# A change to a kernel

A Trainium2 kernel in Tile. Each change is traced through the code before it is run; then its result is given, and at the end why.

## The inputs

From the reference program:

~~~python
D_MODEL = 1024
BATCH = 1
SEQ = 256
DEPTH = 2
GRID_W = 64
CTX_LEN = 256
NA_HEADS = 8
NA_HEAD_DIM = 64
NA_KH = 8
NA_KW = 16
NA_W = NA_HEADS * NA_HEAD_DIM
MLA_HEADS = 8
MLA_NOPE = 64
MLA_ROPE = 32
MLA_V = 64
MLA_Q_LORA = 256
MLA_KV_LORA = 128
MLA_OUT_W = MLA_HEADS * MLA_V
ROPE_THETA = 10000.0
Q_BLOCK = 128
MIX_W = NA_W + MLA_OUT_W
IN_COLS = 3 * NA_W + MLA_Q_LORA + MLA_KV_LORA + MLA_ROPE
SPLITS = [NA_W, 2 * NA_W, 3 * NA_W, 3 * NA_W + MLA_Q_LORA, 3 * NA_W + MLA_Q_LORA + MLA_KV_LORA]
POOL_WINDOWS = (2, 4, 8, 16)
POOL_GROUPS = len(POOL_WINDOWS)
POOL_GROUP = D_MODEL // POOL_GROUPS
FFN_DIM = 2816
N_EXPERTS = 8
TOP_K = 2
EXPERT_DIM = 3584
N_ATTN_LAYERS = (DEPTH + 1) // 2
N_POOL_LAYERS = DEPTH // 2
DEEPNORM_ALPHA = (2 * DEPTH) ** 0.25
DEEPNORM_BETA = (8 * DEPTH) ** -0.25
LN_EPS = 1e-5
RMS_EPS = 1e-6
kernel_name = 'hybrid_na_mla_pool_moe_trunk'
_drawn_inputs = setup_inputs
def setup_inputs(seed: int = 0) -> dict:
    key = jax.random.key(seed)
    ks = iter(jax.random.split(key, 40))
    def nrm(shape, scale):
        return jax.random.normal(next(ks), shape, jnp.float32) * scale
    D = D_MODEL
    beta = DEEPNORM_BETA
    return {
        'x': nrm((BATCH, SEQ, D), 1.0),
        'c': nrm((BATCH, D), 1.0),
        'ctx': nrm((BATCH, CTX_LEN, D), 1.0),
        'c_ctx': nrm((D,), 1.0),
        'mod_w': nrm((DEPTH, D, 6 * D), D ** -0.5),
        'mod_b': nrm((DEPTH, 6 * D), 0.02),
        'ln1_g': 1.0 + nrm((DEPTH, D), 0.02),
        'ln1_b': nrm((DEPTH, D), 0.02),
        'ln2_g': 1.0 + nrm((DEPTH, D), 0.02),
        'ln2_b': nrm((DEPTH, D), 0.02),
        'attn_w_in': nrm((N_ATTN_LAYERS, D, IN_COLS), D ** -0.5),
        'na_rel_bias': nrm((N_ATTN_LAYERS, NA_HEADS, 2 * NA_KH - 1, 2 * NA_KW - 1), 0.5),
        'mla_q_norm': 1.0 + nrm((N_ATTN_LAYERS, MLA_Q_LORA), 0.02),
        'mla_w_q_up': nrm((N_ATTN_LAYERS, MLA_Q_LORA, MLA_HEADS * (MLA_NOPE + MLA_ROPE)), MLA_Q_LORA ** -0.5),
        'mla_kv_norm': 1.0 + nrm((N_ATTN_LAYERS, MLA_KV_LORA), 0.02),
        'mla_w_kv_up': nrm((N_ATTN_LAYERS, MLA_KV_LORA, MLA_HEADS * (MLA_NOPE + MLA_V)), MLA_KV_LORA ** -0.5),
        'attn_w_out': nrm((N_ATTN_LAYERS, MIX_W, D), MIX_W ** -0.5 * beta),
        'ffn_w_gate': nrm((N_ATTN_LAYERS, D, FFN_DIM), D ** -0.5),
        'ffn_w_up': nrm((N_ATTN_LAYERS, D, FFN_DIM), D ** -0.5),
        'ffn_w_down': nrm((N_ATTN_LAYERS, FFN_DIM, D), FFN_DIM ** -0.5 * beta),
        'pool_w': nrm((N_POOL_LAYERS, POOL_GROUPS, POOL_GROUP, POOL_GROUP), POOL_GROUP ** -0.5 * beta),
        'pool_scale': 1.0 + nrm((N_POOL_LAYERS, D), 0.02),
        'moe_router': nrm((N_POOL_LAYERS, D, N_EXPERTS), D ** -0.5),
        'moe_w_gate': nrm((N_POOL_LAYERS, N_EXPERTS, D, EXPERT_DIM), D ** -0.5),
        'moe_w_up': nrm((N_POOL_LAYERS, N_EXPERTS, D, EXPERT_DIM), D ** -0.5),
        'moe_w_down': nrm((N_POOL_LAYERS, N_EXPERTS, EXPERT_DIM, D), EXPERT_DIM ** -0.5 * beta),
    }
def setup_inputs(seed=0):
    import zlib
    import numpy as np
    out = dict(_drawn_inputs(seed))
    spreads = {}
    factors = {'na_rel_bias': 4.786, 'mla_q_norm': 8.0, 'mla_kv_norm': 8.0, 'pool_scale': 23.898}
    for name, (base, spread) in spreads.items():
        noise = np.random.default_rng([zlib.crc32(name.encode()), seed]).standard_normal(out[name].shape)
        drawn = base * np.exp(spread * noise) if base else spread * noise
        out[name] = __import__('jax').numpy.asarray(drawn.astype(out[name].dtype))
    for name, factor in factors.items():
        out[name] = (out[name] * factor).astype(out[name].dtype)
    return out
~~~

## The kernel

This version passes the check below. Parts that the changes do not touch are left out, as marked.

~~~python
from contextlib import ExitStack
import numpy as np
import concourse.bass as bass
import concourse.tile as tile
from concourse import mybir
F32 = mybir.dt.float32
F32R = mybir.dt.float32r
I32 = mybir.dt.int32
AF = mybir.ActivationFunctionType
OP = mybir.AluOpType
AX = mybir.AxisListType
PSUM = bass.MemoryType.PSUM
SP = mybir.EngineType.SP
PE = mybir.EngineType.PE
P = 128
D = 1024
KB = D // P
S = 256
# ... lines 19 to 78 left out
        self.tiles, self.m = tiles, m
# ... lines 80 to 83 left out
class Trunk:
    def __init__(self, tc, I, out, dbg=None):
        self.tc, self.nc, self.I, self.out, self.dbg = tc, tc.nc, I, out, dbg or {}
# ... lines 87 to 90 left out
        return self.psp.tile([P, 512], F32, name=name, bufs=1 if name == "o" else 3)
    def acc(self):
        return self.psa.tile([P, 512], F32, name="acc")
# ... lines 94 to 97 left out
        return pool.tile([P, 2048], F32, name="wt")
# ... lines 99 to 106 left out
    def rsqrt(self, v, n):
# ... lines 108 to 112 left out
        V.tensor_scalar(y.bitcast(I32), i, -1.0, float(0x5f3759df), op0=OP.mult, op1=OP.add)
        for _ in range(3):
            V.tensor_mul(t, y, y)
            V.scalar_tensor_tensor(t, t, -0.5, v, op0=OP.mult, op1=OP.mult)
            V.scalar_tensor_tensor(y, t, 1.5, y, op0=OP.add, op1=OP.mult)
        return y
    def split(self, hi, lo, src, eng=None):
        nc = self.nc
        nc.scalar.copy(hi, src)
        return (eng or nc.vector).tensor_sub(lo, src, hi.bitcast(F32))
    def mm3(self, out, lh, ll, rh, rl, start, stop):
        nc = self.nc
        nc.tensor.matmul(out, lh, rh, start=start, stop=False, skip_group_check=True)
        nc.tensor.matmul(out, lh, rl, start=False, stop=False, skip_group_check=True)
        return nc.tensor.matmul(out, ll, rh, start=False, stop=stop, skip_group_check=True)
    def transposes(self, dst, srcs, copy, pool=None):
        nc = self.nc
        t = (pool or self.ps)()
        for j, s in enumerate(srcs):
            nc.tensor.transpose(t[0:s.shape[1], j * P:(j + 1) * P], s, self.ident)
        copy(dst, t)
    def new_stats(self):
        return self.sm.tile([P, NT, 2], F32, name="bmv")
    def rstd(self, mv):
# ... lines 137 to 141 left out
        V.scalar_tensor_tensor(nb, mv[:, :, 0], -1.0, r, op0=OP.mult, op1=OP.mult)
# ... lines 143 to 150 left out
    def build(self):
        tc, nc, I = self.tc, self.nc, self.I
        with ExitStack() as st:
# ... lines 154 to 167 left out
            self.ident = cst[:, C_ID:C_ID + P]
# ... lines 169 to 176 left out
    def columns(self, dst, vecs):
        n = dst.shape[1]
        row = self.const.tile([n, P], F32, name=f"row{n}")
        at = 0
# ... lines 181 to 185 left out
        self.nc.tensor.transpose(t[:, 0:n], row, self.ident[0:n, 0:n])
        self.nc.vector.tensor_copy(dst, t[:, 0:n])
    def vectors(self):
        nc, I = self.nc, self.I
# ... lines 190 to 199 left out
        nc, I = self.nc, self.I
# ... lines 201 to 211 left out
    def mod_tile(self, w):
# ... lines 213 to 215 left out
        raw = self.mp.tile([P, 512], F32, name="raw")
        nc.scalar.copy(raw, t)
        return raw
    def mod_sums(self, t, w):
        for k in range(8):
            q = k % 4
            self.nc.tensor.matmul(t[q * 32:q * 32 + 32], self.cS[:, k], w[k], start=(k < 4), stop=(k >= 4),
                                  skip_group_check=True)
    def mod_cols(self, raw, dst, bias):
        nc = self.nc
        t = self.ps()
        for j in range(4):
            nc.tensor.matmul(t[:, 2 * j:2 * j + 2], raw[:, j * P:(j + 1) * P], self.cst[:, C_SELT:C_SELT + 2],
                             start=(j == 0), stop=True, skip_group_check=True)
        nc.vector.tensor_add(dst, t[:, 0:8].rearrange("p (j v) -> p j v", v=2), bias[:, :, None].to_broadcast([P, 4, 2]))
    def mod_issue(self, layer, n, finish, pool=None, on_pe=False):
        nc, I = self.nc, self.I
# ... lines 233 to 236 left out
        acc = None if on_pe else self.mp.tile([P, 512], F32, name="raw")
        job = self.mod_parts(w, mb, acc, finish)
# ... lines 239 to 242 left out
    def mod_parts(self, w, mb, acc, finish):
        nc = self.nc
        if acc is None:
            t = self.ps()
            self.mod_sums(t, w)
            acc = self.mp.tile([P, 512], F32, name="raw")
            nc.vector.tensor_add(acc, t, mb)
            yield
            finish(acc, None, self.four)
            return
        for k in range(8):
            nc.vector.scalar_tensor_tensor(acc, w[k], self.ccol[:, k:k + 1], mb if k == 0 else acc, op0=OP.mult, op1=OP.add)
            if k % 2:
                yield
        finish(acc, self.mod_bank, self.ones)
# ... lines 258 to 266 left out
    def sum_rows(self, dst):
        def finish(acc, bank, rows):
            nc = self.nc
            t = self.ps(bank)
            nc.tensor.matmul(t, rows, acc, start=True, stop=True)
            nc.scalar.copy(dst, t)
        return finish
    def sum_cols(self, dst):
        def finish(acc, bank, rows):
            nc = self.nc
            t = self.ps(bank)
            for j in range(4):
                nc.tensor.matmul(t[:, j:j + 1], acc[:, j * P:(j + 1) * P], rows[:, 0:1], start=(j == 0), stop=True,
                                 skip_group_check=True)
            nc.vector.tensor_copy(dst, t[:, 0:4])
        return finish
    def layer0_attention(self):
        tc, nc, I = self.tc, self.nc, self.I
# ... lines 285 to 287 left out
        with ExitStack() as st:
# ... lines 289 to 307 left out
            def turn_x(x, c0, k2s, copy):
                for k2 in k2s:
                    self.transposes(xT[:, 2 * k2:2 * k2 + 2, c0:c0 + S], [x[:, tt, (2 * k2 + u) * P:(2 * k2 + u + 1) * P] for u in range(2) for tt in range(2)],
                                    lambda d, t: copy(d, t.rearrange("p (u q) -> p u q", u=2)))
            turn_x(xl, 0, range(4), nc.scalar.copy)
# ... lines 313 to 321 left out
            def modulated(half):
                for k in range(half * 4, half * 4 + 4):
                    h = tmp.tile([P, 512], F32, name="sc", bufs=4)
                    nc.vector.tensor_scalar(h[:, 0:S], xT[:, k, 0:S], mcol[:, 1, k, 0:1], mcol[:, 0, k, 0:1], op0=OP.mult, op1=OP.add)
# ... lines 326 to 351 left out
            outs = [(tt, self.acc(), 0 if tt < 2 else 256) for tt in range(4)]
# ... lines 353 to 362 left out
            for tt, t, c0 in outs:
                nc.scalar.copy(lat[:, tt, c0:416], t[:, c0:416])
# ... lines 365 to 368 left out
            junk = tmp.tile([P, S], F32, name="sc", bufs=4)
# ... lines 370 to 373 left out
            nc.vector.tensor_scalar(ss[:, 0:2], ss[:, 0:2], 1.0 / 256, RMS_EPS, op0=OP.mult, op1=OP.add)
            nc.vector.tensor_scalar(ss[:, 2:6], ss[:, 2:6], 1.0 / 128, RMS_EPS, op0=OP.mult, op1=OP.add)
            rs = self.rsqrt(ss, 6)
            for tt in range(4):
                if tt < 2:
                    nc.vector.tensor_scalar(lat[:, tt, 0:256], lat[:, tt, 0:256], rs[:, tt:tt + 1], None, op0=OP.mult)
                nc.vector.tensor_scalar(lat[:, tt, 256:384], lat[:, tt, 256:384], rs[:, 2 + tt:3 + tt], None, op0=OP.mult)
# ... lines 381 to 404 left out
            qcT = ap.tile([P, 2, S], F32, name="qcT")
            kvT = ap.tile([P, 512], F32, name="kvT")
            KT = ap.tile([96, 8, 512], F32, name="t16")
            QT = ap.tile([96, 8, S], F32, name="o8")
            def latents():
                for b in range(2):
                    self.transposes(qcT[:, b], [lat[:, tt, b * P:(b + 1) * P] for tt in range(2)],
                                    lambda d, t: nc.vector.tensor_scalar(d, t[:, 0:S], self.vcol[:, 48 + b:49 + b], None, op0=OP.mult))
                self.transposes(kvT, [lat[:, tt, 256:384] for tt in range(4)],
                                lambda d, t: nc.vector.tensor_scalar(d, t, self.vcol[:, 50:51], None, op0=OP.mult))
            def latent_keys():
                krT = tmp.tile([32, 512], F32, name="sc", bufs=4)
                self.transposes(krT, [lat[:, tt, 384:416] for tt in range(4)], lambda d, t: nc.vector.tensor_copy(d, t[0:32]))
                for h in range(8):
                    nc.gpsimd.tensor_copy(KT[64:96, h], krT)
                for h2 in range(4):
                    t = self.ps()
                    for u in range(2):
                        nc.tensor.matmul(t[u * 64:u * 64 + 64], wkv[:, 2 * h2 + u, 0:64], kvT, start=True, stop=True,
                                         skip_group_check=True)
                    for u in range(2):
                        nc.scalar.copy(KT[0:64, 2 * h2 + u], t[u * 64:u * 64 + 64])
            qn2 = ap.tile([P, 2048], F32, name="va")
            def latent_queries(tt):
                qn = qn2[:, tt * 1024:tt * 1024 + 768].rearrange("p (h f) -> p h f", f=96)
                for g in range(2):
                    t = self.ps()
                    for b in range(2):
                        nc.tensor.matmul(t[:, 0:384], qcT[:, b, tt * P:(tt + 1) * P], wq[:, b, g * 384:(g + 1) * 384],
                                         start=(b == 0), stop=(b == 1))
                    nc.scalar.copy(qn[:, g * 4:g * 4 + 4], t[:, 0:384].rearrange("p (h f) -> p h f", f=96))
                rope(qn[:, :, 64:96], tt, 8)
                return qn
            def turn_queries(qn, tt):
                for g in range(2):
                    self.transposes(QT[:, g * 4:g * 4 + 4, tt * P:(tt + 1) * P], [qn[:, g * 4 + j] for j in range(4)],
                                    lambda d, t: nc.scalar.copy(d, t[0:96].rearrange("p (h q) -> p h q", h=4)))
            qaT = ap.tile([P, 4, S], F32, name="qaT")
            kaT = ap.tile([P, 4, 512], F32, name="kaT")
            for j in range(4):
                t = self.ps()
                transposed(w, j, t, S)
                nc.vector.tensor_scalar(qaT[:, j], t[:, 0:S], 0.125, None, op0=OP.mult)
                if j == 0:
                    next_mod()
                if j == 2:
                    latents()
            w = wn
            wv = self.stream_rows(w_in[:, :, 1024:1536])
            next_mod()
            qns = []
            for j in range(4):
                t = self.ps()
                transposed(w, j, t, 512)
                nc.scalar.copy(kaT[:, j], t)
                if j < 2:
                    qns.append(latent_queries(j))
                if j == 1:
                    latent_keys()
                    next_mod()
                if j > 1:
                    turn_queries(qns[j - 2], j - 2)
            rb = I["na_rel_bias"]
            brev = [self.stream_slot()[:, 0:1536] for _ in range(2)]
            for rr in range(2):
                for h in range(8):
                    nc.sync.dma_start(brev[h // 4][rr * 64:rr * 64 + 64, (h % 4) * 384:(h % 4 + 1) * 384].rearrange("p (a b) -> p a b", a=6),
                                      bass.AP(tensor=rb.tensor, offset=rb.offset + h * 465 + (5 - rr) * 31 - 48,
                                              ap=[[1, 64], [31, 6], [1, 64]]))
            next_mod()
            va = ap.tile([P, 4, 512], F32, name="va")
            bias = ap.tile([P, 3200], F32, name="lw")[:, 0:3072].rearrange("p (h a b) -> p h a b", h=8, a=6)
            mask = self.cst[:, C_MASK:C_MASK + 64]
            bflat = bias.rearrange("p h a b -> p (h a) b")
            def bias_block(j):
                t = self.ps()
                nc.tensor.matmul(t, self.cst[:, C_REV:C_REV + P], brev[j // 3][:, (j % 3) * 512:(j % 3 + 1) * 512], start=True, stop=True)
                nc.vector.tensor_add(bflat[:, j * 8:j * 8 + 8], t.rearrange("p (a b) -> p a b", a=8),
                                     mask[:, None, :].to_broadcast([P, 8, 64]))
            self.rotate_o = False
            w_out = I["attn_w_out"][0].rearrange("(k p) f -> p k f", p=P)
# ... lines 486 to 491 stand in the diff
                    blk, u, qt = units[i + n]
                    h = (blk % 4) * 2 + u
                    qs = slice(qt * P, (qt + 1) * P)
                    if blk < 4:
                        nc.tensor.matmul(s_ps[n], qaT[u * 64:u * 64 + 64, blk, qs], kaT[u * 64:u * 64 + 64, blk], start=True, stop=True)
                    else:
                        nc.tensor.matmul(s_ps[n], QT[:, h, qs], KT[:, h], start=True, stop=True)
                for n in range(2):
                    softmax(i + n, s_ps[n])
            def softmax(i, s_ps):
                blk, u, qt = units[i]
                h = (blk % 4) * 2 + u
                nmax = self.sm.tile([P, 1], F32, name="nmax", bufs=4)
                sc = tmp.tile([P, 512], F32, name="sc", bufs=4)
                scale = 1.0
                if blk < 4:
                    nc.vector.tensor_add(s_ps[:, 0:S], s_ps[:, 0:S],
                                         bias[:, h, 2 - 2 * qt:6 - 2 * qt].rearrange("p a b -> p (a b)"))
                nc.vector.reduce_max(nmax, s_ps, axis=AX.X, negate=True)
                if blk >= 4:
                    scale = MLA_SCALE
                    nc.vector.tensor_scalar(nmax, nmax, scale, None, op0=OP.mult)
# ... lines 514 to 527 stand in the diff
                for kt in range(4):
                    for u in range(2):
                        h = (blk % 4) * 2 + u
                        nc.tensor.matmul(o_ps[u * 64:u * 64 + 64, 0:S], v[:, kt, h * 64:h * 64 + 64], PTs[blk, u][:, kt],
                                         start=(kt == 0), stop=(kt == 3), skip_group_check=True)
                self.split(oH[:, blk], oL[:, blk], o_ps[:, 0:S])
            def out_stream(half):
                hs = slice(half * 512, (half + 1) * 512)
                for b in (4, 0):
                    w = self.stream(w_out[:, b:b + 4, hs])
                    nc.gpsimd.tensor_mul(w, w, g1[:, None, hs].to_broadcast([P, 4, 512]))
                    ws[half, b] = w
            def out_split(half, blk, hl, eng=None):
                self.split(hl[:, 0], hl[:, 1], ws[half, blk // 4 * 4][:, blk % 4], eng)
                wp[half, blk] = hl
            def project(half, n):
                blk = blocks[n]
                w = wp[half, blk]
                for tt in range(2):
                    self.mm3(y_ps[tt][half], oH[:, blk, tt * P:(tt + 1) * P], oL[:, blk, tt * P:(tt + 1) * P], w[:, 0], w[:, 1],
                             n == 0, n == KB - 1)
            outs = [(tt, self.acc(), 0) for tt in range(4)]
            def meanwhile(k2):
                if k2 in (1, 2):
                    scores(2 * k2 - 2)
                if k2 > 1:
                    next_mod()
            natural(wv, 512, outs, meanwhile)
            for tt, t, _ in outs:
                nc.scalar.copy(va[:, tt], t)
            vm = e8k(0)
            oH = e8k(1, F32R).rearrange("p a (b q) -> p (a b) q", q=S)
            oL = e8k(2, F32R).rearrange("p a (b q) -> p (a b) q", q=S)
            for tt in range(4):
                t = self.acc()
                nc.tensor.matmul(t, kvT[:, tt * P:(tt + 1) * P], wkv[:, :, 64:128], start=True, stop=True)
                nc.scalar.copy(vm[:, tt], t)
            y_ps = [[self.acc()] for tt in range(2)]
            out_stream(0)
            later, w0 = [], e8k(3, F32R)
            for i, (blk, u, qt) in enumerate(units):
                if i in (8, 16, 26):
                    self.mod_finish(int(i < 26), "o")
                    if mods:
                        self.mod_issue(*mods.pop(0))
                if i in (2, 4, 6, 8, 10, 12):
                    bias_block(i // 2 - 1)
                if i % 2 == 0 and i + 4 < len(units):
                    scores(i + 4)
                turn(i)
                if i % 4 == 0 and i:
                    values(units[i - 1][0])
                if i % 4 == 2:
                    if i > 4:
                        project(0, i // 4 - 1)
                    out_split(0, blk, w0[:, 2 * (i // 4 % 2):2 * (i // 4 % 2) + 2])
                if i == 16:
                    out_stream(1)
                if i == 19:
                    places = [ap.tile([P, 8, 512], F32R, name="t16"), ap.tile([P, 4, 512], F32R, name="o8"), e8k(0, F32R)]
                    later = [t[:, 2 * j:2 * j + 2] for t in places for j in range(t.shape[1] // 2)]
                if i > 20 and later:
                    out_split(1, blocks[8 - len(later)], later.pop(0), nc.gpsimd)
            self.ffn_first = self.ffn_load(0)
            self.ffn_parts = []
            for w in self.ffn_first[:2]:
                t = self.stream_slot().bitcast(F32R).rearrange("p (i k f) -> p i k f", i=2, k=KB)
                self.split(t[:, 0], t[:, 1], w[:, :, 0:P])
                self.ffn_parts.append((t[:, 0], t[:, 1]))
            self.pe_order = ExitStack()
            self.pe_order.enter_context(tc.manual_schedule(engines={PE}))
            values(blocks[-1])
            project(0, KB - 1)
            for tt in range(2):
                y_ps[tt].append(self.acc())
            for n in range(KB):
                project(1, n)
            t = self.ps("o")
            for i in range(4):
                nc.tensor.matmul(t, self.ones, self.cst[:, 0:512], start=True, stop=True)
# ... lines 608 to 611 left out
            for tt in range(2):
                nc.vector.tensor_scalar(xl[:, tt, 0:512], xl[:, tt, 0:512], mv[:, tt, 0:1], r[:, tt:tt + 1], op0=OP.subtract, op1=OP.mult)
# ... lines 614 to 623 left out
        I, f0 = self.I, c * 256
# ... lines 625 to 644 left out
    def ffn_back(self, a, wd, accs, first, last, tmp, eng, bufs=12):
# ... lines 646 to 653 left out
    def dense_chunk(self, hT, wg, wu, wd, bws, accs, first, last, tmp):
        nc = self.nc
        for j, bw in enumerate(bws):
            t = self.ps()
            for w, c0 in ((wg, 0), (wu, S)):
                for k in range(KB):
                    nc.tensor.matmul(t[0:bw, c0:c0 + S], w[k][:, j * P:j * P + bw], hT[k],
                                     start=(k == 0), stop=(k == KB - 1), skip_group_check=True)
# ... lines 662 to 668 left out
    def residual_stats(self, x, y, alpha=ALPHA, order=((0, 0), (0, 1), (1, 0), (1, 1))):
# ... lines 670 to 672 left out
        for tt, h in order:
# ... lines 674 to 676 left out
            else:
                nc.vector.scalar_tensor_tensor(z, z, alpha, y(tt, h), op0=OP.mult, op1=OP.add)
# ... lines 679 to 682 left out
    def layer0_ffn_and_rest(self, xn1):
        tc, nc, I = self.tc, self.nc, self.I
        with ExitStack() as st0:
# ... lines 686 to 690 left out
            with ExitStack() as st:
# ... lines 692 to 701 left out
                for k2 in range(4):
                    for j, (u, tt) in enumerate((u, tt) for u in range(2) for tt in range(2)):
                        nc.tensor.transpose(zp[k2][:, j * P:(j + 1) * P], xn1[:, tt, (2 * k2 + u) * P:(2 * k2 + u + 1) * P], self.ident)
                zs = {}
                def modulated(k2, u, on_vector):
# ... lines 707 to 710 left out
                    if on_vector:
                        nc.vector.tensor_scalar(d, t, self.ab[:, 0, k:k + 1], self.ab[:, 1, k:k + 1], op0=OP.mult, op1=OP.add)
                    else:
                        nc.scalar.activation(d, t, AF.Identity, bias=self.ab[:, 1, k:k + 1], scale=self.ab[:, 0, k:k + 1])
                def hi(k2):
                    nc.scalar.copy(h2H[:, 2 * k2:2 * k2 + 2], zs[k2].rearrange("p (u q) -> p u q", u=2))
# ... lines 717 to 737 left out
                nc.gpsimd.tensor_scalar(self.four, self.ones, self.cst[:, C_SELT:C_SELT + 1], None, op0=OP.mult)
# ... lines 739 to 744 left out
                def between(c):
# ... lines 746 to 757 left out
                    if c == 5:
                        self.vcol2 = fp.tile([P, 32], F32, name="vcol2")
                        t = self.ps()
                        nc.tensor.transpose(t[:, 0:32], self.vrow2, self.ident[0:32, 0:32])
# ... lines 762 to 793 left out
                accs = [[self.acc() for h in range(2)] for tt in range(2)]
# ... lines 795 to 797 left out
                def back(j, a, wd, m):
                    end = self.ffn_back(a, wd[:, m], accs, j in (0, LASTC), j in (LASTC - 1, NJ - 1), tmp, None)
                    if j == LASTC - 1:
                        for h in range(2):
                            hs = slice(h * 512, (h + 1) * 512)
                            for tt in range(2):
                                z = tmp.tile([P, 512], F32, name="z", bufs=2)
                                nc.vector.tensor_mul(z, accs[tt][h], self.g2[:, hs])
                                nc.vector.scalar_tensor_tensor(x[:, tt, hs], x[:, tt, hs], ALPHA, z, op0=OP.mult, op1=OP.add)
# ... lines 807 to 852 left out
                def norm(mv, r, nb):
                    for tt in range(2):
                        nc.vector.tensor_scalar(x[:, tt, hf(0)], x[:, tt, hf(0)], mv[:, tt, 0:1], r[:, tt:tt + 1], op0=OP.subtract, op1=OP.mult)
                        nc.scalar.activation(x[:, tt, hf(1)], x[:, tt, hf(1)], AF.Identity, bias=nb[:, tt:tt + 1], scale=r[:, tt:tt + 1])
                yp = [[self.acc() for h in range(2)] for tt in range(2)]
                m2.append(sums(1))
                norm(mv, r, nb)
                for h in range(2):
                    for tt in range(2):
                        nc.tensor.matmul(yp[tt][h], alpha, rows["b"][:, hf(h)], start=True, stop=False, skip_group_check=True)
                mixT = fp.tile([P, KB, S], F32, name="hT")
                A = self.A
                for c2 in range(KB // 2):
                    t = self.ps()
                    for u in range(2):
                        c = 2 * c2 + u
                        cs = slice(c * P, (c + 1) * P)
                        nc.tensor.matmul(t[:, u * S:(u + 1) * S], x[:, 0, cs], A[:, 0, c // 2], start=True, stop=False, skip_group_check=True)
                        nc.tensor.matmul(t[:, u * S + 120:(u + 1) * S], x[:, 1, cs], A[:, 1, c // 2, 120:S], start=False, stop=True,
                                         skip_group_check=True)
                    for u in range(2):
                        c = 2 * c2 + u
                        nc.vector.scalar_tensor_tensor(mixT[:, c], t[:, u * S:(u + 1) * S], self.ab1[:, 0, c:c + 1], m2[c // 4][:, c % 4],
                                                       op0=OP.mult, op1=OP.add)
# ... lines 877 to 880 left out
                def mix(h, tt):
                    for gg in range(2):
                        g = 2 * h + gg
                        for b in range(2):
                            nc.tensor.matmul(yp[tt][h][:, gg * S:(gg + 1) * S], mixT[:, 2 * g + b, tt * P:(tt + 1) * P], self.pw[:, g, b],
                                             start=False, stop=(b == 1), skip_group_check=True)
# ... lines 887 to 904 left out
        nc, I = self.nc, self.I
# ... lines 906 to 924 left out
    def to_h3(self, dst, src, k, eng=None):
        if eng:
            eng.tensor_scalar(dst, src, self.ab2[:, 0, k:k + 1], self.ab2[:, 1, k:k + 1], op0=OP.mult, op1=OP.add)
            return
        self.nc.scalar.activation(dst, src, AF.Identity, bias=self.ab2[:, 1, k:k + 1], scale=self.ab2[:, 0, k:k + 1])
    def moe(self, xn, g2b, head, order_of_pe, order_of_all):
        tc, nc, I = self.tc, self.nc, self.I
# ... lines 932 to 962 left out
        for k2 in range(4):
            for j, (u, tt) in enumerate((u, tt) for u in range(2) for tt in range(2)):
                nc.tensor.transpose(zp[k2][:, j * P:(j + 1) * P], xn[:, tt, (2 * k2 + u) * P:(2 * k2 + u + 1) * P], self.ident)
# ... lines 966 to 969 left out
        hi = lambda k2: nc.scalar.copy(hdp(k2)[0], zv(k2))
# ... lines 971 to 988 left out
        part = self.acc()
        V.memset(part[:, 0:S], 0.0)
        for k in range(KB):
            q = k % 4
            nc.tensor.matmul(part[q * 32:q * 32 + E, 0:S], self.rt[:, k], zs[k // 2][:, (k % 2) * S:(k % 2 + 1) * S], start=(k < 4), stop=(k >= 4),
                             skip_group_check=True)
# ... lines 995 to 997 left out
        t = self.acc()
        for tt in range(2):
            nc.tensor.matmul(t[:, tt * E:(tt + 1) * E], ps8[:, tt], cst[:, C_SUM8:C_SUM8 + E], start=True, stop=True,
                             skip_group_check=True)
# ... lines 1002 to 1028 left out
        t = self.acc()
        nc.tensor.matmul(t[:, 0:8], ones, sel[:, 0], start=True, stop=False, skip_group_check=True)
        nc.tensor.matmul(t[:, 0:8], ones, sel[:, 1], start=False, stop=True, skip_group_check=True)
        tp = self.acc()
        nc.tensor.matmul(tp[:, 0:8], cst[:, C_TRI:C_TRI + P], sel[:, 0], start=True, stop=True, skip_group_check=True)
        nc.tensor.matmul(tp[:, 8:16], cst[:, C_TRI:C_TRI + P], sel[:, 1], start=True, stop=False, skip_group_check=True)
        nc.tensor.matmul(tp[:, 8:16], ones, sel[:, 0], start=False, stop=True, skip_group_check=True)
# ... lines 1036 to 1040 left out
        V.scalar_tensor_tensor(key, cnt, 8.0, e8, op0=OP.mult, op1=OP.add)
# ... lines 1042 to 1054 left out
        V.scalar_tensor_tensor(p1, pos, 1.0, sel, op0=OP.add, op1=OP.mult)
# ... lines 1056 to 1080 left out
        def leftover():
# ... lines 1082 to 1086 left out
            V.tensor_scalar(cntr, cntr, 0.125, None, op0=OP.mult)
# ... lines 1088 to 1127 left out
        def gather(pr, which):
# ... lines 1129 to 1136 left out
            for k2 in range(KB // 2):
                t = self.ps()
                for u in range(2):
                    for tt in range(2):
                        nc.tensor.matmul(t[:, u * W:(u + 1) * W], xn[:, tt, (2 * k2 + u) * P:(2 * k2 + u + 1) * P], sl[:, tt, a:b],
                                         start=(tt == 0), stop=(tt == 1), skip_group_check=True)
# ... lines 1143 to 1151 left out
        def scatter_side(pi, pr):
            pr.sg = gat.tile([P, 2, NT, P], F32, name="sgT")
            pr.packs = []
            for n, members in enumerate(PACKS[pi]):
# ... lines 1156 to 1159 left out
                for tt in range(2):
                    g1h = tmp.tile([P, P], F32, name="g1h", bufs=1)
                    o = 0
                    for i in members:
                        r, off, M, _ = pr.info[i]
                        V.tensor_scalar(g1h[:, o:o + M], iota[:, off:off + M], pos_r[:, tt, r:r + 1],
                                        gate_r[:, tt, r:r + 1], op0=OP.is_equal, op1=OP.mult)
                        o += M
                    nc.tensor.transpose(t[0:rows, tt * P:(tt + 1) * P], g1h[:, 0:rows], self.ident)
# ... lines 1169 to 1196 left out
        def finish_last(i):
# ... lines 1198 to 1206 left out
            if n == 0:
                self.rotate_o = False
                pr.ts = [[self.acc(), self.acc()], [self.acc(), self.ps("o")]]
                for tt in range(2):
                    for h in range(2):
                        nc.tensor.matmul(pr.ts[tt][h], self.ident, ymoe[:, tt, h * 512:(h + 1) * 512], start=True, stop=False)
# ... lines 1213 to 1254 left out
        def spread(j):
            spreads.append(t := self.acc())
            g = gat.tile([P, NT, 224], F32, name="sl")[:, :, 0:P]
            for tt in range(2):
                V.tensor_copy(g[:, tt].rearrange("p (e f) -> p e f", e=2), gate[:, tt, 2 * j:2 * j + 2, None].to_broadcast([P, 2, HEAD]))
                nc.tensor.matmul(t[:, tt * P:(tt + 1) * P], g[:, tt], self.ident, start=True, stop=True, skip_group_check=True)
# ... lines 1261 to 1278 left out
        accs = [[self.acc() for h in range(2)] for tt in range(2)]
# ... lines 1280 to 1287 left out
        def residual():
            for tt in range(2):
                for h in range(2):
# ... lines 1291 to 1293 left out
                    V.scalar_tensor_tensor(ymoe[:, tt, hs], y, ALPHA, ymoe[:, tt, hs], op0=OP.mult, op1=OP.add)
                    V.scalar_tensor_tensor(ymoe[:, tt, hs], r_b[:, hs], ALPHA, ymoe[:, tt, hs], op0=OP.mult, op1=OP.add)
# ... lines 1296 to 1301 left out
        for n, (pi, c, r, i) in enumerate(steps):
# ... lines 1303 to 1309 left out
            if c == 0:
                pr.dacc[i] = [self.acc() for _ in range(2 if pr.info[i][2] == P else 1)]
# ... lines 1312 to 1332 left out
        for tt in range(2):
            for h in range(2):
                nc.scalar.copy(ymoe[:, tt, h * 512:(h + 1) * 512], ts[tt][h])
# ... lines 1336 to 1339 left out
        with tc.If(flag != 0):
            with tc.For_i(0, E, 1) as e:
# ... lines 1342 to 1344 left out
                accs = [[self.acc() for h in range(2)] for tt in range(2)]
                for c in range(NC):
                    self.dense_chunk(h3T, *chunk_load(e, c), block(c), accs, c == 0, c == NC - 1, tmp)
                for tt in range(2):
                    for h in range(2):
                        hs = slice(h * 512, (h + 1) * 512)
                        y = tmp.tile([P, 512], F32, name="a")
                        V.scalar_tensor_tensor(y, accs[tt][h], exg[:, tt, 0:1], g2b[:, hs], op0=OP.mult, op1=OP.mult)
# ... lines 1353 to 1361 left out
    def last_norm(self, y, sts, rows):
# ... lines 1363 to 1365 left out
        z = self.spool.tile([P, 2048], F32, name="wt").rearrange("p (t d) -> p t d", t=NT)
# ... lines 1367 to 1370 left out
        for tt in (1, 0):
            for h in (1, 0):
                hs = slice(h * 512, (h + 1) * 512)
                o = z[:, tt, hs]
                if tt + h < 2:
                    V.scalar_tensor_tensor(o, y[tt][h], mv[:, tt, 0:1], g[:, hs], op0=OP.subtract, op1=OP.mult)
                    V.scalar_tensor_tensor(o, o, r[:, tt:tt + 1], b[:, hs], op0=OP.mult, op1=OP.add)
# ... lines 1378 to 1383 left out
    def unit_front(self, xg, xp, M, wg, wu, bws, tmp):
# ... lines 1385 to 1402 left out
        for k in range(KB):
            for i, w in enumerate((wg, wu)):
                for q, (f0, f1) in enumerate(cols):
                    b = i * 64 + q * M
                    nc.tensor.matmul(t[b:b + M, 0:f1 - f0], xg[:, k], w[k][:, f0:f1],
                                     start=(k == 0), stop=(k == KB - 1), skip_group_check=True)
# ... lines 1409 to 1414 left out
    def unit_turn(self, a, M, bws, tmp):
        nc = self.nc
        t = self.ps()
        if M == P:
            aL = tmp.tile([P, 4, P], F32R, name="aT")
            aH = tmp.tile([P, 4, P], F32R, name="aH", bufs=1)
            for b, bw in enumerate(bws):
                nc.tensor.transpose(t[0:bw, b * P:(b + 1) * P], a[:, b * P:b * P + bw], self.ident)
# ... lines 1423 to 1430 left out
        for b in range(nb):
            bw = short if b == nb - 1 else P
            nc.tensor.transpose(t[0:bw, b * 64:(b + 1) * 64], a[0:64, b * P:b * P + bw], self.ident[0:64, 0:64])
        if short < P:
            nc.vector.tensor_copy(aT[:, 0:nb - 1, 0:64], t[:, 0:(nb - 1) * 64].rearrange("p (b q) -> p b q", q=64))
            f = 0
            if M == 32:
                f = M
                nc.tensor.transpose(t[:, nb * 64:nb * 64 + M], a[0:M, P:2 * P], self.ident[0:M, 0:M])
# ... lines 1440 to 1444 left out
    def unit_back(self, aT, M, wd, bws, dacc, first, last, tmp):
# ... lines 1446 to 1458 left out
        for j, bw in enumerate(bws):
            q, b = j // nb, j % nb
            for q2 in range(nd):
                nc.tensor.matmul(dacc[0][q2 * M:(q2 + 1) * M, 0:Dn], aT[0:bw, b, q * M:(q + 1) * M],
                                 wd[j][0:bw, q2 * Dn:(q2 + 1) * Dn],
                                 start=(first and j == 0), stop=(last and j == 3), skip_group_check=True)
# ... lines 1465 to 1482 left out
~~~

## The check

Each version is built for the chip and then run in the instruction-level simulator with its race detector on. The run must end, and the outputs must be finite and agree with the reference within bounds. A version can fail by a data race, a semaphore race, a deadlock, NaN or inf, wrong values, a read of memory that it has not written, or a refusal by the build. The simulator fills memory that was never written with NaN and refuses most reads of bytes that still belong to an earlier tile. Tile gives a tile its slot at its first write; tiles of one tag take their slots in the order in which the code first writes them, while other ready work may be reordered; a deadlock over slots is found when the kernel is built.

## Change 1, to the kernel above

~~~diff
--- before.py
+++ after.py
@@ -486,6 +486,7 @@
             blocks = (4, 5, 6, 7, 0, 1, 2, 3)
             units = [(blk, u, qt) for blk in blocks for qt in range(2) for u in range(2)]
             scs, PTs, ws, wp = {}, {}, {}, {}
+            dgs = ap.tile([P, 4, P], F32, name="qcT")
             def scores(i):
                 s_ps = [self.ps() for _ in range(2)]
                 for n in range(2):
@@ -514,14 +515,17 @@
                 den = self.sm.tile([P, 1], F32, name="den", bufs=4)
                 nc.scalar.activation(sc, s_ps, AF.Exp, bias=nmax, scale=scale, accum_out=den)
                 nc.vector.reciprocal(den, den)
-                nc.vector.tensor_scalar(sc, sc, den, None, op0=OP.mult)
+                nc.vector.tensor_scalar(dgs[:, i % 4], self.ident, den, None, op0=OP.mult)
                 scs[i] = sc
             def turn(i):
                 blk, u, qt = units[i]
                 if (blk, u) not in PTs:
                     PTs[blk, u] = tmp.tile([P, 4, S], F32, name="PT", bufs=5)
-                self.transposes(PTs[blk, u][:, :, qt * P:(qt + 1) * P], [scs[i][:, kt * P:(kt + 1) * P] for kt in range(4)],
-                                lambda d, t: nc.scalar.copy(d, t.rearrange("p (k q) -> p k q", k=4)), self.acc)
+                t = self.acc()
+                for kt in range(4):
+                    nc.tensor.matmul(t[:, kt * P:(kt + 1) * P], scs[i][:, kt * P:(kt + 1) * P], dgs[:, i % 4], start=True, stop=True,
+                                     skip_group_check=True)
+                nc.scalar.copy(PTs[blk, u][:, :, qt * P:(qt + 1) * P], t.rearrange("p (k q) -> p k q", k=4))
             def values(blk):
                 o_ps = self.ps("o")
                 v = va if blk < 4 else vm
~~~

### Trace

1. The diff, hunk by hunk.
 - Hunk 1 adds `dgs = ap.tile([P, 4, P], F32, name="qcT")`: 512 fp32 per partition under the tag of the earlier `qcT` (`[P, 2, S]`, also 512 fp32).
 - Hunk 2, in `softmax(i)`, replaces the in-place scaling of `sc` by a write of `dgs[:, i % 4]` from `self.ident` and `den`.
 - Hunk 3, in `turn(i)`, replaces four transposes by four matmuls with stationary `scs[i]` and moving `dgs[:, i % 4]`, into an `acc` bank, followed by the ScalarE copy.

2. Hunk 1: does the shared tag collide? The old `qcT` is written in `latents()` (at `j == 2` of the first loop) and read by `latent_queries(j)` for j = 0, 1. The first write to `dgs` is in `softmax(0)`, reached from `meanwhile(1)`, after both. No printed read of `qcT` comes later, so its release precedes the first write of `dgs` and waits on nothing from the new tile. The sizes match at 2048 bytes, so no space is added.

3. Hunk 3, algebra: a matmul computes `lhsT.T @ rhs`. With `lhsT = sc[:, kt block]` (query by key) and rhs = diag(1/den), out[key, q] = sc[q, key] / den[q]. That equals the old normalised transpose. Both operands are fp32 in SBUF, 128 by 128, and the output is 128 columns in one bank.

4. Hunk 3, accumulate flags: each of the four matmuls has `start=True` on disjoint columns of one bank. The Trainium skill's PSUM page says a first matmul clears the bank's bits but not its data, and overwrites its own elements. Each column block gets only one matmul, so nothing is lost. ScalarE then reads all 512 written columns.

5. Hunk 2, operands: `self.ident` is `[P, P]` in SBUF, `den` a `[P, 1]` scalar and `dgs[:, i % 4]` is `[P, P]`, which is legal on VectorE. The slice is fully written before any read of it.

6. Is a ring of four deep enough? The order of calls by hand:
 - `meanwhile`: k2 = 1 calls `scores(0)`, giving softmax 0 and 1. k2 = 2 calls `scores(2)`, giving softmax 2 and 3. Slices 0 to 3 are now written and none is read yet.
 - Main loop, i = 0: `if i % 2 == 0 and i + 4 < len(units): scores(i + 4)` stands before `turn(i)`. So `softmax(4)` and `softmax(5)` write `dgs[:, 0]` and `dgs[:, 1]`, and only then does `turn(0)` read `dgs[:, 0]`.
 - i = 1: `turn(1)` reads slice 1, last written by `softmax(5)`.
 - i = 2: `scores(6)` writes slices 2 and 3, then `turn(2)` reads slice 2.
 In code order six units are scored before the first is turned, so four slices are too few. Taken alone this would pair unit 0's exponentials with unit 4's denominators.

7. Does the run get that far? Dependencies follow code order, so the matmuls of `turn(0)` wait for the `tensor_scalar` of `softmax(4)` on `dgs[:, 0]`. That instruction needs `den` of unit 4, which comes from `nc.scalar.activation(sc, s_ps, AF.Exp, ..., accum_out=den)`. The same activation is the first write of unit 4's `sc`.

8. The slot for that `sc`: `tmp.tile([P, 512], F32, name="sc", bufs=4)`. Units 0 to 3 hold the four slots. Each is released after its last reader, the matmuls of `turn(0)` to `turn(3)` through `scs[i]`. Unit 4's activation therefore waits for one of those turns.

9. Can any turn go first? `turn(0)` needs softmax 4, `turn(1)` needs softmax 5, `turn(2)` needs softmax 6 and `turn(3)` needs softmax 7. First writes within tag `sc` follow code order, so 5, 6 and 7 come after 4. Every possible release depends on unit 4's activation, which waits for a release: a closed cycle.

10. Why the old version escaped: its scaling wrote unit 4's own `sc`, so `turn(0)` depended only on unit 0. The scheduler could run it ahead of the activation of unit 4. The new write to a shared tile removes that freedom. Tracking by slice or by the whole of `dgs` makes no difference.

11. Other places: `den` has `bufs=4` and unit 0's is last read by its own `tensor_scalar`, so it frees. The PSUM tags are requested as before.

12. Weighing: the wrong denominators of step 6 would appear only if the instructions could run. The slot cycle of steps 7 to 9 holds on every schedule and is met first, when the build allocates slots. The forecast is a deadlock found at the build.

Verdict before the run: it deadlocks (chance of passing: 3 in 100).

### Result

The version deadlocked.

~~~text
DeadlockException: Deadlock detected!
Tile sc_1144 (needed by I-1148, InstActivation from kernel.py::516) is waiting for a slot of tag 'sc' (without tag= or offset=, a tile's tag is its name) of pool 'atmp' (bufs=4); all of that tag's slots are held by sc_1006, sc_1014, sc_958, sc_966.
Tile raw_1312 (needed by I-1313, InstTensorScalarPtr from kernel.py::254) is waiting for a slot of tag 'raw' (without tag= or offset=, a tile's tag is its name) of pool 'mp0' (bufs=2); all of that tag's slots are held by raw_1029, raw_1074.
Tile wt_1506 (needed by I-1507, InstDMACopy from kernel.py::102) is waiting for a slot of tag 'wt' (without tag= or offset=, a tile's tag is its name) of pool 'spool' (bufs=6); all of that tag's slots are held by wt_1132, wt_1135, wt_1307, wt_1309, wt_883, wt_884.
Tile w_1177 (needed by I-1179, InstMatmult from kernel.py::499) is waiting for a slot of tag 'w' (without tag= or offset=, a tile's tag is its name) of pool 'psp' (bufs=3); all of that tag's slots are held by w_1139, w_1140, w_1176.
If the tiles on a line above must be live at the same time, raise bufs= for their tag or give some of them another tag.
  line 1483, in kernel: with tile.TileContext(nc) as tc:
~~~

## Trying a fix

Steps 6 to 9 found it. sc_1144, needed by I-1148 at line 516, is unit 4's exponential tile; sc_958, sc_966, sc_1006 and sc_1014 are those of units 0 to 3. Scoring each pair only after its slices are turned makes four slices suffice, without more space.

~~~diff
--- before.py
+++ after.py
@@ -577,7 +577,7 @@
                 if i in (2, 4, 6, 8, 10, 12):
                     bias_block(i // 2 - 1)
-                if i % 2 == 0 and i + 4 < len(units):
-                    scores(i + 4)
                 turn(i)
+                if i % 2 and i + 3 < len(units):
+                    scores(i + 3)
                 if i % 4 == 0 and i:
                     values(units[i - 1][0])
~~~

After `turn(0)` and `turn(1)`, `scores(4)` rewrites slices 0 and 1 while units 2 and 3 hold the others; this repeats through `scores(30)` at i = 27. At most four `sc` tiles are live in code order. `scores(16)` at i = 13 still follows `bias_block(5)` at i = 12. No space is added. The remaining risk is the changed order of requests around tags `w` and `raw`, and left-out lines; it weighs little. Chance of passing: 88 in 100.

The patched version passed the check.

The pass bears out that the old order of calls made the slot cycle: the patch changes only that order, the build finds no deadlock and the outputs are within bounds. The patched version was not run on a chip. The patch cures the fault: both turns of a pair now precede the rewrite of their slices. It gives up the code-order lead, four units scored before `turn(0)` instead of six. The diagonal matmuls stay, and the printed code shows no other place to mend.

## Why change 1 failed

The deciding rule, that tiles of one tag are first written in code order, is one of the check's stated rules. It keeps the activations of units 5 to 7 behind that of unit 4, so no other turn can free a slot first. Before the change, each unit's scaling wrote its own `sc`, and `turn(0)` could run ahead of unit 4 although the code traces it later.

On a chip. The build stops while the instructions are being ordered, so no program exists and nothing reaches a chip.

The trace in hindsight. The deciding steps are 7 to 9, and they hold: the message confirms the tag, the count of four and the waiting activation.

Step 1 counts three hunks, but the diff prints two: the `softmax` and `turn` changes stand in one hunk. The argument does not rest on that count.

The recount agrees: six units, 0 to 5, are scored before `turn(0)`, and both `qcT` shapes are 512 fp32, 2048 bytes.

Steps 2 and 6 rest partly on the left-out body of `natural`, which likely calls `meanwhile` with 1 and 2.

The second fault, the denominator of unit i + 4 used for unit i, never ran, since the build stopped first. In the patched version `scores(i + 3)` follows `turn(i)` at odd i, so slices of units i - 1 and i are rewritten only after both were read.

To carry over. When a software-pipelined stage starts writing a shared ring, count how many units are produced before the first is consumed, and check whether a consumer now waits on a later unit whose own tile needs the slot which that consumer would release.
